# A change to a kernel

A Trainium2 kernel in raw Bass. Each change is traced through the code before it is run; then its result is given, and at the end why.

## The inputs

From the reference program:

~~~python
D_MODEL = 1024
BATCH = 1
SEQ = 256
DEPTH = 1
HEAD_DIM = 64
D_MIX = D_MODEL
GDN_HEADS = (D_MIX // 2) // HEAD_DIM
GDN_WIDTH = GDN_HEADS * HEAD_DIM
SWA_Q_HEADS = (D_MIX - GDN_WIDTH) // HEAD_DIM
SWA_KV_HEADS = 2
SWA_GROUP = SWA_Q_HEADS // SWA_KV_HEADS
SWA_WIDTH = SWA_Q_HEADS * HEAD_DIM
SWA_KV_WIDTH = SWA_KV_HEADS * HEAD_DIM
WINDOW = 128
CONV_WIDTH = 4
CHUNK = 64
D_FF = ((8 * D_MODEL // 3 + 255) // 256) * 256
PROJ_WIDTH = 4 * GDN_WIDTH + 2 * GDN_HEADS + SWA_WIDTH + 2 * SWA_KV_WIDTH
EPS = 1e-6
DEPTH_2 = 2
N_MIXERS = 2
N_HEADS = 16
HEAD_DIM_2 = D_MODEL // N_HEADS
CONV_WIDTH_2 = 3
BRANCHES = ((128, 1), (512, 4), (2048, 16))
NUM_BUCKETS = 32
MAX_DISTANCE = 2048
D_FF_2 = ((8 * D_MODEL // 3 + 255) // 256) * 256
NEG_INF = -1e30
_drawn_inputs = setup_inputs
def setup_inputs(seed=0):
    out = dict(first_inputs(seed))
    for name, value in second_inputs(seed + 1).items():
        if name != "x":
            out[name + "_2"] = value
    return out
def setup_inputs(seed=0):
    import zlib
    import numpy as np
    out = dict(_drawn_inputs(seed))
    spreads = {}
    factors = {'q_norm_w': 3.393, 'k_norm_w': 3.835, 'rel_bias_2': 3.025, 'sinks': 6.881}
    for name, (base, spread) in spreads.items():
        noise = np.random.default_rng([zlib.crc32(name.encode()), seed]).standard_normal(out[name].shape)
        drawn = base * np.exp(spread * noise) if base else spread * noise
        out[name] = __import__('jax').numpy.asarray(drawn.astype(out[name].dtype))
    for name, factor in factors.items():
        out[name] = (out[name] * factor).astype(out[name].dtype)
    return out
~~~

## The kernel

This version passes the check below. Parts that the changes do not touch are left out, as marked.

~~~python
from contextlib import ExitStack
import numpy as np
import concourse.bass as bass
from concourse import mybir
F32, F32R = mybir.dt.float32, mybir.dt.float32r
ALU, ACT, AX = mybir.AluOpType, mybir.ActivationFunctionType, mybir.AxisListType
P = 128
T = 256
TT = T // P
HALF = P // 2
D = 1024
KD = D // P
# ... lines 13 to 24 left out
W_IN, W_OUT = 0, 11
# ... lines 26 to 33 left out
MOD_AT = ((0, 8), (9, 1), (10, 1), (W_OUT, 2 + EARLY_BLOCKS), (W_OUT + 2, 2), (LOOP_W, 6 - EARLY_BLOCKS)) + tuple((FFN_BASE[0] + 3 * j + 2, 1) for j in (2, 3, 4, 5))
# ... lines 35 to 54 left out
    at, n = {}, 0
    for w in range(FFN_BASE[0]):
        n += 1
        at[w] = n
# ... lines 59 to 78 left out
    at = {w: w % 3 for w in range(FFN_BASE[0])}
# ... lines 80 to 87 left out
SLOT = slots()
FORMER = {w: max((v for v in range(w) if SLOT[v] == SLOT[w]), default=None) for w in range(N_WEIGHTS)}
CONSTS = dict(ident=P, headsel=2, ones=1, flip=P, tri=P, future=P, levels=(NEXP + 1) * P, alibi=384)
VECS = dict(c=8, norm1=8, norm2=8, mix0=8, mix1=8, ffn0=8, ffn1=8, final=8, b_ada=48, conv_w=48,
            conv_k=24, gdn_w=1, qn_w=1, kn_w=1, dt_bias=8, a_log=8, sinks=8)
def columns(spec):
    out, at = {}, 0
# ... lines 95 to 101 left out
BIG_LIST = [(n, "dve") for n in ("kb01", "kb23", "q01", "q23")] + [("eg", "act")] \
    + [(n, "dve") for n in ["v0", "v1", "kt"] + [f"{u}{gi}" for u in ("G", "kk", "qk") for gi in range(4)]
       + ["sk", "sq01", "sq23"]] + [(f"tr{gi}", "act") for gi in range(4)]
# ... lines 105 to 108 left out
class Semaphores:
    def __init__(self, new):
# ... lines 111 to 120 left out
        self.masks_loaded = new("masks_loaded")
        self.gab_loaded = new("gab_loaded")
        self.t5_loaded = new("t5_loaded")
        self.t5_stored = new("t5_stored")
        self.tables_loaded = new("tables_loaded")
# ... lines 126 to 131 stand in the diff
        self.dve_step = new("dve_step")
        self.act_step = new("act_step")
        self.hi_ready = new("hi_ready")
        self.lo_ready = new("lo_ready")
# ... lines 136 to 174 left out
        self.proj_evac = new("proj_evac")
# ... lines 176 to 220 left out
        self.o_rms = new("o_rms")
        self.o_rows = new("o_rows")
        self.o_gated = new("o_gated")
        self.o_hi_done = new("o_hi_done")
# ... lines 225 to 230 stand in the diff
        self.exp_ready = new("exp_ready")
        self.sums_inverted = new("sums_inverted")
        self.probs_ready = new("probs_ready")
        self.probs_first_ready = new("probs_first_ready")
# ... lines 235 to 238 left out
        self.pv_lo = new("pv_lo")
# ... lines 240 to 252 left out
def build(nc, stream, x_in, consts_in, vectors_in, gab_in, t5_onehot, t5_log, rel_bias, out):
    t5_scratch = nc.dram_tensor("t5_scratch", (16, 384), F32, kind="Internal")
    with ExitStack() as ctx:
# ... lines 256 to 284 left out
        sink2 = sb("sink2", [P, 8, 2])
        def normed(n):
            return [h_parts[:, at:at + KD * T].rearrange("p (k t) -> p k t", k=KD) for at in (H_SHIFT[n], H_SHIFT[n] + KD * T)]
        h_hi, h_lo = normed(0)
# ... lines 289 to 291 left out
        def vecs(name):
            a, b = V_AT[name]
            return vec[:, a:b]
# ... lines 295 to 325 left out
        flat = lambda b: b.rearrange("p a b -> p (a b)")
        mod_rows = [[inv_b[:, 1024 * i + 512 * u:1024 * i + 512 * u + 512] for u in range(2)] for i in range(2)]
        ada_raw = [flat(AT), flat(qkT), flat(X), flat(kqb[:, 0:8, :])]
        mod_accs = [None, flat(kqb[:, 0:8, :]), flat(kqb[:, 8:12, :]), None]
# ... lines 330 to 344 left out
        below_cols = flat(kqb[:, 8:12, :]).rearrange("p (g c) -> p g c", g=2)
# ... lines 346 to 368 left out
        along = flat(pT2[:, :, :])[:, 0:D]
        y_rows = flat(t5[:, :, :])[:, 0:TT * D].rearrange("p (t d) -> p t d", t=TT)
        mod_accs[3] = flat(sc2[:, :, :])[:, 0:BLOCK // 2]
        acc = ctx.enter_context(nc.psum_tensor("acc", [P, 2048], F32))
        A = [acc[:, 512 * i:512 * (i + 1)] for i in range(4)]
# ... lines 374 to 379 stand in the diff
        turn_banks = {2: Bs[2:4] + A[0:2], 3: A, 4: Bs[2:4] + Bs[0:2], 5: Bs[2:4] + A[0:2]}
        BIGB = [B[0], B[1], B[3], A[0]]
        def halves(block, l):
            if l % 2:
                return block[:, 0:HALF], block[:, HALF:P]
# ... lines 385 to 402 left out
        norm_scale = [a1[:, :], a2[:, :], vecs("mix0"), vecs("ffn0"), vecs("mix1"), vecs("ffn1"), vecs("final")]
        shift2 = mods[:, 24:32]
        gate1, gate2 = mods[:, 16:24], mods[:, 40:48]
        def pair_of(tiles, w):
            pair = tiles[SLOT[w] // 3][:, 0:2, :].rearrange("p two c -> p (two c)")
            return pair.rearrange("p (k two c) -> p k two c", k=KD, two=2)
        def pieces_of(tiles, w):
            if SLOT[w] == 2:
                return tiles[0][:, 2, :].rearrange("p (k c) -> p k c", k=KD)
            return pair_of(tiles, w)[:, :, SLOT[w] % 3, :]
# ... lines 413 to 418 left out
        def row_pieces(tiles, w, k, c):
            if SLOT[w] == 2:
                return tiles[0][:, 2, D * k + 512 * c:D * k + 512 * c + 512]
            return pieces_of(tiles, w)[:, 4 * k + 2 * c:4 * k + 2 * c + 2, :]
# ... lines 423 to 518 left out
        def _(act):
            steps = [0]
            def link(ins):
                steps[0] += 1
                ins.then_inc(s.act_step, 1)
                act.wait_ge(s.act_step, steps[0])
# ... lines 525 to 530 left out
            def hi(w):
                r = weight_load(w)
                act.wait_ge(raw_landed[r % RING], (r // RING + 1) * 16)
                if FORMER[w] is not None:
                    act.wait_ge(s.block_used, STEP[FORMER[w]])
                act.activation(high_of(w), raw_of(r), ACT.Copy).then_inc(s.hi_ready, 1)
            def squares(n):
                link(act.activation(root_tmp[:, :], ones, ACT.Sqrt))
                if n:
                    hi(FFN_BASE[0] + 1)
# ... lines 541 to 549 left out
            def row_copy(n):
                act.wait_ge(s.rstd_ready, ROWED.index(n) + 1)
                act.activation(rrow[:, :], B[3][:, 256:512], ACT.Copy).then_inc(s.row_copied, 1)
            def h_high(n, ks=range(KD)):
                for k in ks:
# ... lines 555 to 557 left out
                    else:
                        act.activation(normed(n)[0][:, k, :], nt[:, k, :], ACT.Copy).then_inc(s.h_hi_ready, 1)
            act.wait_ge(s.vectors_loaded, 16)
            act.wait_ge(s.pool_zeroed, 1)
            act.activation(c_columns[:, :, 0], vecs("c"), ACT.Silu).then_inc(s.c_act, 1)
            act.activation(c_act[:, :], vecs("c"), ACT.Silu).then_inc(s.c_act, 1)
# ... lines 564 to 566 left out
            def mod_rows_copy(half, u):
                act.wait_ge(s.ada_used, 4 * half + 2 * u + 2)
                act.activation(mod_rows[half][u], B[u][:, :], ACT.Copy).then_inc(s.rows_copied, 1)
# ... lines 570 to 572 left out
            for q in range(4):
                act.activation(high_of(0)[:, 2 * q:2 * q + 2, :], raw_of(r)[:, 2 * q:2 * q + 2, :], ACT.Copy).then_inc(s.first_hi, 1)
                if q == 1:
                    mod_rows_copy(0, 1)
            hi(1)
# ... lines 578 to 580 left out
            act.activation(gab_wh[:, :], gab_w[:, :], ACT.Copy).then_inc(s.gab_hi, 1)
# ... lines 582 to 591 left out
            for w in range(6):
                hi(w + 2)
# ... lines 594 to 598 left out
                act.activation(pad[:, :, 3:259], A[w % 4].rearrange("p (a b) -> p a b", a=2), ACT.Copy).then_inc(s.pad_ready, 1)
                if w:
                    feature(w - 1)
                if w == 0:
                    act.wait_ge(s.gab_product, 1)
                    act.activation(gabT, B[0][0:16, 0:T], ACT.Copy).then_inc(s.gab_copied, 1)
                if w == 2:
# ... lines 606 to 608 left out
                    act.activation(gt[:, 4, 0:8], vecs("a_log"), ACT.Exp).then_inc(s.gate_exp, 1)
# ... lines 610 to 612 left out
            def window_queries(w):
                act.wait_ge(s.block_used, w + 1)
                act.activation(qs[:, 2 * (w - 6):2 * (w - 6) + 2, :], two(A[w % 4]), ACT.Copy).then_inc(s.proj_evac, 1)
                act.activation(head_sq[w - 2], A[w % 4], ACT.Square).then_inc(s.head_squared, 1)
            def gates(w):
                act.wait_ge(s.block_used, w + 1)
                act.activation(zT[:, 2 * (w - 9):2 * (w - 9) + 2, :], two(A[w % 4]), ACT.Copy).then_inc(s.proj_evac, 1)
            hi(8)
# ... lines 621 to 624 left out
            hi(9)
# ... lines 626 to 628 left out
            hi(10)
            act.wait_ge(s.block_used, 9)
            act.activation(ks[:, :], A[0][:, 0:256], ACT.Copy).then_inc(s.proj_evac, 1)
            act.activation(swa_vT, A[0][:, 256:512], ACT.Copy).then_inc(s.proj_evac, 1)
# ... lines 633 to 637 left out
                act.activation(DT[:, gi, :], DT[:, gi, :], ACT.Exp).then_inc(s.d_ready, 1)
            act.wait_ge(s.head_inv, 2)
            act.activation(ss[:, 2, :], ss[:, 1, :], ACT.Sqrt).then_inc(s.head_rms, 1)
            gates(9)
# ... lines 642 to 647 stand in the diff
                act.wait_ge(s.negmax_ready, 2 * a + hhs[0] // 2 + 1 if a < 2 else a + 3)
                for hh in hhs:
                    for part, (c0, c1) in enumerate(((0, 256), (256, 384))):
                        act.activation(sc[:, hh, c0:c1], sc[:, hh, c0:c1], ACT.Exp,
                                       bias=st[:, 1, 2 * hh + part:2 * hh + part + 1],
                                       accum_out=st[:, 2, 2 * hh + part:2 * hh + part + 1]).then_inc(s.exp_ready, 1)
                if a < 2 and hhs[-1] == 3:
                    act.activation(st[:, 3, :], st[:, 3, :], ACT.Exp).then_inc(s.exp_ready, 1)
            def divide_first_block(a, sc):
                act.wait_ge(s.sums_inverted, a + 1)
                st = soft_of(a)
                for hh in range(4):
                    act.activation(sc[:, hh, 256:384], sc[:, hh, 256:384], ACT.Copy,
                                   scale=st[:, 5, 2 * hh + 1:2 * hh + 2]).then_inc(s.probs_first_ready, 1)
            def probs_copy(a, bank, pT):
                if a == 0:
                    act.wait_ge(s.row_scaled, 2)
                for hh in range(4):
                    act.wait_ge(s.ptrans_ready, 4 * a + hh + 1)
                    act.activation(pT[:, hh, :], bank[hh][:, 0:384], ACT.Copy).then_inc(s.ptrans_copied, 1)
            def pv_high(a, bank, dst):
                act.wait_ge(s.pv_ready, a + 1)
                act.activation(dst, bank.rearrange("p (a b) -> p a b", a=2), ACT.Copy).then_inc(s.pv_hi, 1)
            def compact_copy(l, p):
                act.wait_ge(s.xc_ready, 2 * (l - 1) + p + 1)
                act.activation(XC[:, p, :], B[2 + p][:, :], ACT.Copy).then_inc(s.xc_copied, 1)
            def below_copy(l, p):
                act.wait_ge(s.p_ready, 2 * (l - 1) + p + 1)
                act.activation(Pm[:, p, :], B[p][:, 0:256], ACT.Copy).then_inc(s.p_copied, 1)
            def corner_copy(p):
                act.wait_ge(s.p_ready, 2 * (NEXP - 1) + p + 1)
                act.activation(Pm6[p], B[p][HALF:P, :], ACT.Copy).then_inc(s.corner_copied, 1)
            def full_copy(n, gi, bank):
                act.wait_ge(s.xf_ready, n)
                act.activation(X[:, gi, :], bank[:, :], ACT.Copy).then_inc(s.xf_copied, 1)
            for gi in range(4):
                act.wait_ge(s.xtr_ready, gi + 1)
                act.activation(X[:, gi, :].rearrange("p (i lo hi) -> p i lo hi", lo=4, hi=32),
                               big(f"tr{gi}")[:, :].rearrange("p (i hi lo) -> p i lo hi", lo=4, hi=32), ACT.Copy).then_inc(s.x_copied, 1)
            for l in range(1, NEXP):
                for p in range(2):
                    compact_copy(l, p)
                    below_copy(l, p)
# ... lines 691 to 700 stand in the diff
                if l == 5:
                    probs_copy(0, A, pT1)
                    divide_first_block(1, sc_other)
                    pv_high(0, A[0], h_hi[:, 4:6, :])
# ... lines 705 to 710 left out
            hi(13)
            probs_copy(1, A, pT1)
            pv_high(1, A[0], h_hi[:, 6:8, :])
            act.wait_ge(s.u_ready, 1)
            act.activation(u0, B[0][:, :], ACT.Copy).then_inc(s.u_copied, 1)
            act.wait_ge(s.proj_evac, 6)
            act.activation(zT[:, :, :], zT[:, :, :], ACT.Silu).then_inc(s.gates_ready, 1)
            act.wait_ge(s.o0_ready, 1)
            for par in range(2):
                rows = slice(64 * par, 64 * par + 64)
                act.activation(oT[rows, :, 0:P], B[2 + par][rows, :].rearrange("p (a b) -> p a b", a=4), ACT.Copy).then_inc(s.o_copied, 1)
            act.wait_ge(s.vn_ready, 1)
            act.activation(vn, B[0][:, :], ACT.Copy).then_inc(s.vn_copied, 1)
            act.wait_ge(s.o1_ready, 1)
            for par in range(2):
                rows = slice(64 * par, 64 * par + 64)
                act.activation(oT[rows, :, P:T], B[par][rows, :].rearrange("p (a b) -> p a b", a=4), ACT.Copy).then_inc(s.o_copied, 1)
# ... lines 728 to 731 left out
            for i in range(2):
                act.wait_ge(s.o_gated, i + 1)
                act.activation(h_hi[:, 2 * i:2 * i + 2, :], oT[:, 2 * i:2 * i + 2, :], ACT.Copy).then_inc(s.o_hi_done, 1)
            hi(14)
            hi(15)
# ... lines 737 to 742 left out
            def hid_high(f, j):
                act.wait_ge(s.ht_ready, JF * f + j + 1)
                act.activation(hid_parts(j)[0].rearrange("p a b -> p (a b)"), B[2][:, :], ACT.Copy).then_inc(s.hid_hi_ready, 1)
            def spread(f, half):
                act.wait_ge(s.bc_ready, f + half + 1)
                act.activation(along[:, 512 * half:512 * half + 512], B[3][:, :], ACT.Copy).then_inc(s.bc_copied, 1)
# ... lines 749 to 764 left out
            def ffn(f, following):
# ... lines 766 to 771 left out
                for j in range(JF):
                    if j:
                        hi(down_block(f, j - 1))
                    if f == 0 or j:
                        hi(gate_block(f, j + 1) if j < JF - 1 else down_block(f, j))
                    if j == 0:
                        hi(gate_block(f, 1) + 1)
# ... lines 779 to 781 left out
                    if f + j == 0:
                        act.wait_ge(s.h_lo_ready, 8 * 2)
                        for i, (c, t) in enumerate(BY_FEATURES):
                            act.wait_ge(s.xt_psum, i + 1)
                            act.activation(xt[:, t, 512 * c:512 * c + 512], A[2 * c + t], ACT.Copy).then_inc(s.xt_copied, 1)
                    elif 0 < j < JF - 1:
                        hi(gate_block(f, j + 1) + 1)
                    elif j and following:
                        hi(following)
# ... lines 791 to 793 left out
                    if j == JF - 1 and following:
                        hi(following + 1)
                    if j:
                        hid_high(f, j)
                if following:
                    hi(following + 2)
            ffn(0, CONV_BASE)
            turn(2)
            for i in range(4):
                w = CONV_BASE + 3 * i
                if i == 0:
                    hi(w + 3)
                    row_copy(2)
                hi(w + 4)
                hi(w + 5)
                hi(w + 6)
                act.wait_ge(s.by_ready, i + 1)
                act.activation(o_hi[:, 2 * i:2 * i + 2, :], yb, ACT.Copy).then_inc(s.by_hi, 1)
            for w in range(FFN_BASE[1], FFN_BASE[1] + 3):
                hi(w)
# ... lines 814 to 816 left out
            for i in range(5):
                w, a = QKV_BASE + 3 * i, i + 1
                if i == 0:
                    hi(w + 3)
                    row_copy(4)
                if i < 4:
                    hi(w + 4)
                if i:
                    exps(a, sc2)
                if i == 4:
                    hi(FFN_BASE[2])
                    hi(FFN_BASE[2] + 1)
                if i < 4:
                    hi(w + 5)
                    hi(w + 6)
                    act.wait_ge(s.block_used, STEP[w + 2])
                    for t in range(TT):
                        act.activation(v2[:, i % 2, t, :], A[2][:, 256 * t:256 * t + 256], ACT.Copy, scale=rms[:, t:t + 1]).then_inc(s.v_scaled, 1)
# ... lines 835 to 837 left out
            hi(FFN_BASE[2] + 2)
# ... lines 839 to 844 left out
            def rows_copy(c):
                act.wait_ge(s.y_turned, c + 1)
                act.activation(stage[:, 4 * c:4 * c + 4, 0:P], final_bank(c, 0).rearrange("p (k c) -> p k c", k=4),
                               ACT.Copy).then_inc(s.staged_act, 1)
# ... lines 849 to 854 left out
            act.activation(lower, lower, ACT.Copy, scale=rms[:, 0:1]).then_inc(s.y_scaled, 1)
# ... lines 856 to 861 left out
        def _(dve):
            steps = [0]
            def link(ins):
                steps[0] += 1
                ins.then_inc(s.dve_step, 1)
                dve.wait_ge(s.dve_step, steps[0])
            def lo(w):
                dve.wait_ge(s.hi_ready, w)
                dve.tensor_tensor(low_of(w), raw_of(weight_load(w)), high_of(w), ALU.subtract).then_inc(s.lo_ready, 1)
            def accumulate(m):
                r = mod_load(m)
                part = max(i for i in range(4) if MOD_START[i] <= m)
                k = m - MOD_START[part]
                mod_acc = mod_accs[part]
                dve.wait_ge(raw_landed[r % RING], 16 * (r // RING + 1))
                if k:
                    dve.wait_ge(s.mod_accumulated, m - MOD_START[1])
                if part < 2:
                    new = mod_acc_first if k < FIRST_BLOCKS else mod_acc
                    old = mod_acc_first if k <= FIRST_BLOCKS else mod_acc
                    if k == 0:
                        dve.tensor_scalar(new, raw[:, r % RING, :], c_act[:, 0:1], None, ALU.mult).then_inc(s.mod_accumulated, 1)
                    else:
                        dve.scalar_tensor_tensor(out=new, in0=raw[:, r % RING, :], scalar=c_act[:, k:k + 1],
                                                 in1=old, op0=ALU.mult, op1=ALU.add).then_inc(s.mod_accumulated, 1)
                    return
                lower, upper = raw[:, r % RING, 0:BLOCK // 2], raw[:, r % RING, BLOCK // 2:]
                if k == 0:
                    link(dve.tensor_scalar(mod_acc, lower, c_act[:, 0:1], None, ALU.mult))
                else:
                    link(dve.scalar_tensor_tensor(out=mod_acc, in0=lower, scalar=c_act[:, 2 * k:2 * k + 1],
                                                  in1=mod_acc, op0=ALU.mult, op1=ALU.add))
                dve.scalar_tensor_tensor(out=mod_acc, in0=upper, scalar=c_act[:, 2 * k + 1:2 * k + 2],
                                         in1=mod_acc, op0=ALU.mult, op1=ALU.add).then_inc(s.mod_accumulated, 1)
            def modulation(part):
# ... lines 897 to 901 left out
                if part % 2 == 0:
                    link(ins)
                    ins = dve.scalar_tensor_tensor(out=a2[:, :], in0=mods[:, 32:40], scalar=1.0, in1=vecs("norm2"),
# ... lines 905 to 913 left out
            def first_low(k):
                dve.wait_ge(s.h_hi_ready, k + 1)
                dve.tensor_tensor(h_lo[:, k, :], nt[:, k, :], h_hi[:, k, :], ALU.subtract).then_inc(s.h_lo_ready, 1)
            def first_scales(half):
# ... lines 918 to 920 left out
                dve.tensor_tensor(a1[:, c], a1[:, c], vecs("norm1")[:, c], ALU.mult).then_inc(s.mod_ready, 1)
            def first_shifts(half):
                c, at = slice(4 * half, 4 * half + 4), 484 + 8 * half
                dve.wait_ge(s.rows_summed, 2 * half + 2)
                dve.tensor_tensor(mods[:, c], STAT[:, at:at + 4], vecs("b_ada")[:, c], ALU.add).then_inc(s.mod_ready, 1)
# ... lines 926 to 948 left out
                    if m == 0:
                        dve.wait_ge(s.mod_ready, 5)
                    dve.scalar_tensor_tensor(out=x[:, m, :], in0=acc[:, 256 * m:256 * m + 256], scalar=gate1[:, m:m + 1], in1=x[:, m, :],
                                             op0=ALU.mult, op1=ALU.add).then_inc(s.x_ready, 1)
# ... lines 953 to 960 stand in the diff
            for k in range(KD):
                dve.tensor_tensor(nt[:, k, :], x[:, k, :], B[3][:, 256:512], ALU.mult).then_inc(s.x_scaled, 1)
            def first_lows(quarters):
                r = weight_load(0)
# ... lines 965 to 978 left out
            lo(1)
# ... lines 980 to 988 left out
            for w in range(6):
# ... lines 990 to 994 left out
                lo(w + 2)
# ... lines 996 to 1018 left out
                if w == 1:
# ... lines 1020 to 1022 left out
                    link(dve.tensor_tensor(v8(gt[:, 6, :]), ga[:, :, 0:8],
                                           vecs("dt_bias").unsqueeze(1).broadcast_to([P, TT, 8]), ALU.add))
# ... lines 1025 to 1049 left out
            four = lambda b: b.rearrange("p (i c) -> p i c", i=4)
            lo(8)
            at = MOD_START[1]
            accumulate(at)
            at += 1
# ... lines 1055 to 1065 stand in the diff
            row_scale("kb01", kbT[:, 0:2, :], kT[:, 0:2, :])
            row_scale("kb23", kbT[:, 2:4, :], kT[:, 2:4, :])
            row_scale("q01", qT[:, 0:2, :], qT[:, 0:2, :])
            accumulate(at)
            at += 1
            lo(10)
            accumulate(at)
# ... lines 1073 to 1100 left out
            accumulate(at)
# ... lines 1102 to 1112 left out
            wait_big("sk")
            dve.wait_ge(s.proj_evac, 3)
            big_read("sk", dve.scalar_tensor_tensor(out=ks[:, :], in0=ks[:, :], scalar=vecs("kn_w"), in1=big("sk")[:, 0:256],
# ... lines 1116 to 1124 left out
            for _ in range(EARLY_BLOCKS):
                accumulate(at)
                at += 1
            lo(W_OUT)
            def softmax_max(a, bank, sc, hhs=range(4)):
                st = soft_of(a)
                for hh in hhs:
# ... lines 1132 to 1136 left out
                    else:
                        ins = dve.tensor_tensor(sc[:, hh, :], t5[:, 4 * (a - 2) + hh, :], bank[hh][:, 0:384], ALU.add)
                    ins.then_inc(s.scores_biased, 1)
                    dve.wait_ge(s.scores_biased, 4 * a + hh + 1)
                    for part, (c0, c1) in enumerate(((0, 256), (256, 384))):
# ... lines 1142 to 1148 stand in the diff
            def softmax_inverse(a):
                st = soft_of(a)
                dve.wait_ge(s.exp_ready, 8 * (a + 1) + min(a + 1, 2))
                if a < 2:
                    link(dve.tensor_tensor(st[:, 4, :], st[:, 2, :], st[:, 3, :], ALU.add))
# ... lines 1154 to 1164 left out
            def pv_low(a, bank, dst, high):
                dve.wait_ge(s.pv_hi, a + 1)
                dve.tensor_tensor(dst, bank.rearrange("p (a b) -> p a b", a=2), high, ALU.subtract).then_inc(s.pv_lo, 1)
            softmax_max(0, A, sc1, range(2))
            for l in range(1, NEXP):
# ... lines 1170 to 1187 left out
                if l == 4:
                    softmax_div(0, sc1)
                    lo(W_OUT + 1)
                if l == 5:
                    softmax_inverse(1)
                    softmax_div(1, sc_other)
# ... lines 1194 to 1206 stand in the diff
            dve.tensor_copy(S1, B[1][:, 0:256]).then_inc(s.s_copied, 1)
            accumulate(at)
            at += 1
            dve.wait_ge(s.r_ready, 1)
            v4 = lambda ap, par: ap.rearrange("p (i two e) -> p i two e", two=2, e=HD)[:, :, par, :]
# ... lines 1212 to 1214 left out
            for _ in range(OUTPUT_BLOCKS):
                accumulate(at)
# ... lines 1217 to 1220 left out
            for i in range(2):
                dve.wait_ge(s.o_rows, i + 1)
                o = oT[:, 2 * i:2 * i + 2, :]
                link(dve.scalar_tensor_tensor(out=o, in0=o, scalar=vecs("gdn_w"), in1=two(B[i]), op0=ALU.mult, op1=ALU.mult))
                dve.wait_ge(s.gates_ready, 1)
                dve.tensor_tensor(o, o, zT[:, 2 * i:2 * i + 2, :], ALU.mult).then_inc(s.o_gated, 1)
            for i in range(2):
                dve.wait_ge(s.o_hi_done, i + 1)
                dve.tensor_tensor(h_lo[:, 2 * i:2 * i + 2, :], oT[:, 2 * i:2 * i + 2, :], h_hi[:, 2 * i:2 * i + 2, :],
                                  ALU.subtract).then_inc(s.o_lo_done, 1)
            while at < MOD_START[3]:
                accumulate(at)
                at += 1
            lo(14)
            lo(15)
            modulation(1)
            lo(FFN_BASE[0] + 1)
# ... lines 1238 to 1287 left out
            def ffn(f, following):
# ... lines 1289 to 1294 left out
                for j in range(JF):
                    if j:
                        lo(down_block(f, j - 1))
                    if f == 0 and j in (2, 3, 4, 5):
                        accumulate(MOD_START[3] + j - 2)
                    if f == 0 or j:
                        lo(gate_block(f, j + 1) if j < JF - 1 else down_block(f, j))
                    if j == 0:
                        lo(gate_block(f, 1) + 1)
# ... lines 1304 to 1306 left out
                    if 0 < j < JF - 1:
                        lo(gate_block(f, j + 1) + 1)
                    elif j and following:
                        lo(following)
# ... lines 1311 to 1315 left out
                if following:
                    lo(following + 1)
# ... lines 1318 to 1320 left out
            for i in range(4):
                w = CONV_BASE + 3 * i
                if i == 0:
                    lo(w + 2)
                    lo(w + 3)
                    dve.wait_ge(s.row_copied, 1)
                    link(dve.tensor_tensor(rrow2[:, :], rrow[:, :], rrow[:, :], ALU.mult))
                lo(w + 4)
                dve.wait_ge(s.block_used, STEP[w + 1])
                link(dve.tensor_tensor(two(c_sb), two(conv_banks[i % 2][1]), both(rrow2[:, :]), ALU.mult))
                lo(w + 5)
# ... lines 1332 to 1347 left out
                lo(w + 6)
                dve.wait_ge(s.by_hi, i + 1)
                dve.tensor_tensor(o_lo[:, 2 * i:2 * i + 2, :], yb, o_hi[:, 2 * i:2 * i + 2, :], ALU.subtract).then_inc(s.by_lo, 1)
            for w in range(FFN_BASE[1], FFN_BASE[1] + 3):
                lo(w)
# ... lines 1353 to 1357 left out
            for i in range(5):
# ... lines 1359 to 1361 left out
                if i < 4:
                    if i == 0:
                        lo(w + 2)
                        lo(w + 3)
                        dve.wait_ge(s.row_copied, 2)
                        link(dve.tensor_scalar(back(rrow2[:, :], TT), rrow[:, :].rearrange("p (n c) -> p n c", n=TT), HD ** -0.5, None, ALU.mult))
                    lo(w + 4)
# ... lines 1369 to 1372 left out
                    lo(w + 5)
# ... lines 1374 to 1376 left out
                if i == 4:
                    lo(FFN_BASE[2])
                    lo(FFN_BASE[2] + 1)
                if i < 4:
                    dve.wait_ge(s.block_used, STEP[w + 1])
                    dve.tensor_tensor(k2[:, i % 2, :, :], two(A[1]), both(rrow[:, :]), ALU.mult).then_inc(s.qk_scaled, 1)
                    lo(w + 6)
                if i:
                    pv_low(a, A[3] if i < 4 else Bs[0], o_lo[:, 2 * i - 2:2 * i, :], o_hi[:, 2 * i - 2:2 * i, :])
            lo(FFN_BASE[2] + 2)
# ... lines 1387 to 1423 left out
        def _(pe):
# ... lines 1425 to 1431 left out
            def three(o, wh, wl, xh, xl, first, last):
                mm(o, wh, xh, first, False)
                mm(o, wh, xl, False, False)
                return mm(o, wl, xh, False, last)
            def column_half(w, bank, ks, after_one=None):
# ... lines 1437 to 1440 left out
                for k in ks:
# ... lines 1442 to 1448 left out
                    for mt in range(2):
                        c = slice(P * mt, P * mt + P)
                        ins = three(bank[:, 256 * mt:256 * mt + 256], wh[:, k, c], wl[:, k, c], h_hi[:, k, :], h_lo[:, k, :],
# ... lines 1452 to 1454 left out
            def column_block(w, bank, n=None, halfway=None, between=None, ahead=2):
# ... lines 1456 to 1460 left out
                for k, mt in order:
# ... lines 1462 to 1468 left out
                    ins = three(bank[:, 256 * mt:256 * mt + 256], wh[:, k, c], wl[:, k, c], h_hi[:, k, :], h_lo[:, k, :],
                                k == 0 and mt == 0, k == KD - 1)
                ins.then_inc(s.block_used, 1)
            def row_block(w, oh_, ol_, k0, first=False, n=None, tiles=range(KD)):
                pe.wait_ge(s.lo_ready, w + 1)
                wh, wl = high_of(w), low_of(w)
                for m in tiles:
                    c = slice(P * (m % 2), P * (m % 2) + P)
                    for k in range(2):
                        ins = three(acc[:, 256 * m:256 * m + 256], wh[:, 4 * k + m // 2, c], wl[:, 4 * k + m // 2, c],
                                    oh_[:, k0 + k, :], ol_[:, k0 + k, :], first and k == 0 and m % 2 == 0, False)
                    if n is not None and m % 2 and m < KD - 1:
                        ins.then_inc(s.acc_tile_done, 1)
                    if n is not None and m in (5, 6):
                        square_sums(n, 2 * m - 10)
                        square_sums(n, 2 * m - 9)
                if tiles[-1] == KD - 1:
                    ins.then_inc(s.block_used, 1)
            def token_rows(w, oh_, ol_, k0, banks, order=BY_FEATURES, first=False, r=None, halfway=None, before_last=None):
                pe.wait_ge(s.lo_ready, w + 1)
                for i, (c, t) in enumerate(order):
# ... lines 1490 to 1495 left out
                    for k in range(2):
                        oh, ol = oh_[:, k0 + k, tok], ol_[:, k0 + k, tok]
                        wh, wl = row_pieces((w_hi, w_hi2), w, k, c), row_pieces((w_lo, w_lo2), w, k, c)
                        mm(bank, oh, wh, first and k == 0, False)
# ... lines 1500 to 1572 left out
            def head_sums(src, tiles, col, width):
                for t in range(TT):
                    for i in range(tiles):
# ... lines 1576 to 1578 left out
            def wait_bank(w):
# ... lines 1580 to 1582 left out
                elif v >= 6:
                    pe.wait_ge(s.proj_evac, v - 5)
# ... lines 1585 to 1590 left out
            for w in range(6):
                project(w)
                if w == 0:
                    pe.wait_ge(s.gab_lo, 1)
                    for k in range(KD):
                        a, b = gab_wh[:, 16 * k:16 * k + 16], gab_wl[:, 16 * k:16 * k + 16]
                        ins = three(B[0][0:16, 0:T], a, b, h_hi[:, k, :], h_lo[:, k, :], k == 0, k == KD - 1)
# ... lines 1598 to 1625 left out
            def rows(name, coef, tiles, rhs=ident, tts=range(TT), width=T):
                before(name)
                for i, tile in enumerate(tiles):
# ... lines 1629 to 1690 left out
            pe.wait_ge(s.proj_evac, 4)
# ... lines 1692 to 1698 left out
            rows("sk", sat, (4,))
# ... lines 1700 to 1705 left out
                for i in range(4):
                    ins = pe.transpose(big(f"tr{gi}")[:, P * i:P * i + P], XT[:, gi, P * i:P * i + P], ident)
                ins.then_inc(s.xtr_ready, 1)
            def scores(a, bank, q, k):
                for b in range(2):
                    for hh in (2 * b, 2 * b + 1):
                        if a == 1:
                            pe.wait_ge(s.scores_biased, hh + 1)
                        elif a > 0:
                            pe.wait_ge(s.ptrans_copied, 4 * a - 4 + hh + 1)
                    for own in (True, False):
                        for hh in (2 * b, 2 * b + 1):
                            r = slice(64 * (hh % 2), 64 * (hh % 2) + 64)
                            if own:
                                mm(bank[hh][:, 0:256], q(b)[r, P:T], k(b)[r, 0:T], True, True)
                            else:
                                mm(bank[hh][:, 256:384], q(b)[r, 0:P], k(b)[r, 0:P], True, True).then_inc(s.scores_ready, 1)
            def transposes(a, bank, sc, perm):
                for hh in range(4):
                    pe.wait_ge(s.probs_ready, 4 * a + hh + 1)
                    if a < 2:
                        pe.wait_ge(s.probs_first_ready, 4 * a + hh + 1)
                    if a == 0:
                        pe.wait_ge(s.scores_biased, 4 + hh + 1)
                    elif a == 1 and hh == 0:
                        pe.wait_ge(s.pv_lo, 1)
                    for i in range(3):
                        ins = pe.transpose(bank[hh][:, P * i:P * i + P], sc[:, hh, P * i:P * i + P], perm)
                    ins.then_inc(s.ptrans_ready, 1)
            def values(a, bank, pT, v, out=None):
                out = bank[0] if out is None else out
                if a > 2:
                    pe.wait_ge(s.pv_lo, a)
# ... lines 1739 to 1746 left out
                ins.then_inc(s.pv_ready, 1)
            swa_q = lambda a: (lambda i: qs[:, 2 * a + i, :])
            swa_k = lambda i: ks[:, :]
            swa_v = lambda t, hh: vs[:, t, 64 * (hh % 2):64 * (hh % 2) + 64]
            pe.wait_ge(s.big_read_dve, big_reads(BIG_INDEX["sq23"], "dve"))
            pe.wait_ge(s.v_ready, 1)
            pe.wait_ge(s.proj_evac, 6)
            scores(0, A, swa_q(0), swa_k)
            def chosen_rows(p):
                for par in range(2):
                    src = XT[:, 2 * p:2 * p + 2, :].rearrange("p g (i two c) -> p (g i) two c", two=2, c=P)[:, :, par, :]
                    ins = mm(B[2 + p][HALF * par:HALF * par + HALF, :].rearrange("p (q c) -> p q c", c=P),
                             second_ident[:, :], src, True, True)
                ins.then_inc(s.xc_ready, 1)
# ... lines 1761 to 1838 left out
            values(1, A, pT1, swa_v)
            pe.wait_ge(s.xt_ready, 4 + 1)
            inv_of = lambda h, t: X[:, 2 * t + h % 2, P * (h // 2):P * (h // 2) + P]
            qk_of = lambda h, t: qkT[:, 2 * t + h % 2, P * (h // 2):P * (h // 2) + P]
            for h in range(8):
# ... lines 1844 to 1851 stand in the diff
                e = slice(HD * h, HD * h + HD)
                ins = mm(B[1][r, HD * (h // 2):HD * (h // 2) + HD], kd[:, e], u0[:, e], True, True)
            ins.then_inc(s.s_ready, 1)
            pe.wait_ge(s.xt_ready, 4 + 2)
            for h in range(8):
                r = slice(64 * (h % 2), 64 * (h % 2) + 64)
                ins = mm(B[2 + h % 2][r, P * (h // 2):P * (h // 2) + P], u0[:, HD * h:HD * h + HD], qk_of(h, 0), True, True)
            ins.then_inc(s.o0_ready, 1)
            pe.wait_ge(s.s_copied, 1)
            for i in range(4):
                for par in range(2):
# ... lines 1863 to 1875 stand in the diff
                i = h // 2
                mm(B[h % 2][r, P * i:P * i + P], vn[:, HD * h:HD * h + HD], qk_of(h, 1), h < 2, False)
            for h in range(8):
                r = slice(64 * (h % 2), 64 * (h % 2) + 64)
                i = h // 2
                ins = mm(B[h % 2][r, P * i:P * i + P], S1[r, HD * i:HD * i + HD], qdT[r, i, :], False, True)
            ins.then_inc(s.o1_ready, 1)
            row_block(W_OUT + 1, h_hi, h_lo, 6, tiles=range(0, 4))
# ... lines 1884 to 1888 left out
            row_block(W_OUT + 1, h_hi, h_lo, 6, tiles=range(4, 6))
# ... lines 1890 to 1898 left out
            row_block(W_OUT + 1, h_hi, h_lo, 6, tiles=range(6, 8))
            modulation(1, range(8))
            pe.wait_ge(s.o_lo_done, 1)
            row_block(W_OUT + 2, h_hi, h_lo, 0)
            modulation(1, range(8, 16))
            pe.wait_ge(s.o_lo_done, 2)
            row_block(W_OUT + 3, h_hi, h_lo, 2, n=1, tiles=range(3))
            modulation(2, range(8))
            row_block(W_OUT + 3, h_hi, h_lo, 2, n=1, tiles=range(3, KD))
# ... lines 1908 to 1939 left out
            def spread(f, half):
# ... lines 1941 to 1944 left out
                v = gate2 if f == 0 else vecs("final")
# ... lines 1946 to 1949 left out
            def ffn(f):
# ... lines 1951 to 1960 left out
                for j in range(1, JF):
# ... lines 1962 to 1972 left out
                    token_rows(down_block(f, j - 1), *hid_parts(j - 1), 0, A, first=j == 1, halfway=lambda: turn_hid(f, j))
# ... lines 1974 to 1984 left out
            for i in range(4):
# ... lines 1986 to 1988 left out
                token_rows(CONV_OUT + i, o_hi, o_lo, 2 * i, Bs, first=i == 0, r=2 if i == 3 else None,
# ... lines 1990 to 1994 left out
            for i in range(5):
# ... lines 1996 to 1999 left out
                if i < 4:
# ... lines 2001 to 2007 left out
                    for t in range(TT):
                        tok = slice(P * t, P * t + P)
                        for k in range(KD):
                            ins = three(A[2][:, 256 * t:256 * t + 256], h_hi[:, k, tok], h_lo[:, k, tok], wh[:, k, :], wl[:, k, :],
                                        k == 0 and t == 0, k == KD - 1)
                    ins.then_inc(s.block_used, 1)
                else:
                    pe.wait_ge(s.v_scaled, TT * i)
                    token_rows(ATT_OUT, o_hi, o_lo, 0, A, first=True, before_last=lambda: pe.wait_ge(s.pv_lo, 5))
# ... lines 2017 to 2021 left out
            pe.wait_ge(s.pv_lo, 6)
# ... lines 2023 to 2069 left out
def lay_out(v):
# ... lines 2071 to 2078 left out
    pair = np.concatenate([np.concatenate([r(64) + 64 * j, r(64) + 64 * (4 + j)]) for j in range(4)])
    starts = [512, 768, 0, 256, 1024, 1280, 1536, 1792]
    w = [cols(w_in, r(a, a + 256)) for a in starts]
    w += [cols(w_in, 2064 + pair[0:256]), cols(w_in, 2064 + pair[256:512]), cols(w_in, r(2576, 2832))]
    w += [rows(w_out, 512 + pair[0:256]), rows(w_out, 512 + pair[256:512]), rows(w_out, r(256)), rows(w_out, r(256, 512))]
# ... lines 2084 to 2106 left out
        k, at = n - MOD_START[part], MOD_COLS[part]
# ... lines 2108 to 2125 left out
    put("sinks", v["sinks"][0][[2 * a + hh // 2 + 4 * (hh % 2) for a in range(2) for hh in range(4)]][None, :])
# ... lines 2127 to 2148 left out
~~~

## The check

Each version is built for the chip and then run in the instruction-level simulator with its race detector on. The run must end, and the outputs must be finite and agree with the reference within bounds. A version can fail by a data race, a semaphore race, a deadlock, NaN or inf, wrong values, a read of memory that it has not written, or a refusal by the build. The simulator fills memory that was never written with NaN and refuses most reads of bytes that still belong to an earlier tile. The race detector takes semaphore waits and drains, with what follows from them, as order. Queue order serves between TensorE's matmuls and transposes, except in the row-tile case below; on another engine it does not order a compute instruction's write after an earlier compute instruction's read, whatever the distance. It also counts as data races, when nothing orders them, two engines on one PSUM bank and 32-partition quadrant, reads included; two matmuls from different row tiles of one tiling mode into one bank and quadrant; and two Pool instructions in which different Q7 cores both read or both write the same 16 partitions, the cores being counted from each operand's start partition. A wait on an engine's compute instruction covers its earlier compute instructions. Most reads of SBUF or PSUM bytes last written under another tensor's name are refused, padding included.

## Change 1, to the kernel above

~~~diff
--- before.py
+++ after.py
@@ -126,6 +126,7 @@
         self.out_stored = new("out_stored")
         self.pool_zeroed = new("pool_zeroed")
         self.c_act = new("c_act")
+        self.sinks_doubled = new("sinks_doubled")
         self.mod_accumulated = new("mod_accumulated")
         self.mod_summed = new("mod_summed")
         self.mod_ready = new("mod_ready")
@@ -225,6 +226,7 @@
         self.o_lo_done = new("o_lo_done")
         self.v_transposed = new("v_transposed")
         self.v_ready = new("v_ready")
+        self.sinks_placed = new("sinks_placed")
         self.scores_ready = new("scores_ready")
         self.scores_biased = new("scores_biased")
         self.negmax_ready = new("negmax_ready")
@@ -374,6 +376,7 @@
         B = [ctx.enter_context(nc.psum_tensor(f"bank{i}", [P, 512], F32)) for i in range(4, 8)]
         STAT = B[2]
         mod_bank = [STAT, B[3], B[2], B[3]]
+        sink_psum = A[3][:, 384:400]
         conv_banks = [[b[:, :] for b in B[0:3]], A[0:3]]
         Bs = [b[:, :] for b in B]
         acc_of = [None, A, Bs, A, A, A]
@@ -642,6 +645,8 @@
             hi(11)
             act.wait_ge(s.v_transposed, 1)
             act.activation(vs[:, :, :].rearrange("p t c -> p (t c)"), A[3][:, 0:T], ACT.Copy).then_inc(s.v_ready, 1)
+            act.wait_ge(s.sinks_doubled, 2)
+            act.activation(sink_psum, flat(sink2[:, :, :]), ACT.Copy).then_inc(s.sinks_placed, 1)
             gates(10)
             def exps(a, sc, hhs=range(4)):
                 st = soft_of(a)
@@ -691,10 +696,10 @@
                 if l == 1:
                     exps(0, sc1, range(2))
                 if l == 2:
+                    hi(12)
                     exps(0, sc1, range(2, 4))
                 if l == 3:
                     exps(1, sc_other, range(2))
-                    hi(12)
                 if l == 4:
                     divide_first_block(0, sc1)
                     exps(1, sc_other, range(2, 4))
@@ -953,8 +958,8 @@
             dve.wait_ge(s.vectors_loaded, 16)
             dve.wait_ge(s.c_act, 2)
             link(dve.tensor_scalar(qk_w[:, :], vecs("qn_w"), HD ** -0.5, None, ALU.mult))
-            link(dve.tensor_copy(sink2[:, :, 0], vecs("sinks")))
-            link(dve.tensor_copy(sink2[:, :, 1], vecs("sinks")))
+            dve.tensor_copy(sink2[:, :, 0], vecs("sinks")).then_inc(s.sinks_doubled, 1)
+            dve.tensor_copy(sink2[:, :, 1], vecs("sinks")).then_inc(s.sinks_doubled, 1)
             link(dve.tensor_scalar(b_scale[:, :], vecs("b_ada")[:, 8:16], 1.0, None, ALU.add))
             inverse_mean(0)
             dve.wait_ge(s.rstd_ready, 1)
@@ -1055,11 +1060,11 @@
             dve.wait_ge(s.head_sums, 1)
             link(dve.tensor_scalar(hs[:, 0, :], STAT[:, 64:96], EPS, None, ALU.add))
             dve.reciprocal(hs[:, 1, :], hs[:, 0, :]).then_inc(s.head_inv, 1)
-            lo(9)
             hsv = hs[:, 2, :].rearrange("p (t c) -> p t c", t=TT)
             dve.wait_ge(s.head_rms, 1)
             dve.tensor_tensor(v8(coefk[:, :]), v8(beta[:, :]), hsv[:, :, 0:8], ALU.mult).then_inc(s.coef_ready, 1)
             dve.tensor_scalar(v8(coefq[:, :]), hsv[:, :, 8:16], HD ** -0.5, None, ALU.mult).then_inc(s.coef_ready, 1)
+            lo(9)
             def row_scale(name, dst, src):
                 wait_big(name)
                 big_read(name, dve.tensor_tensor(dst, src, two(big(name)), ALU.mult))
@@ -1142,7 +1147,8 @@
                         link(dve.tensor_reduce(st[:, 0, 2 * hh + part:2 * hh + part + 1], sc[:, hh, c0:c1], AX.X, ALU.max))
                 c = slice(2 * hhs[0], 2 * hhs[-1] + 2)
                 if a < 2:
-                    sk = sink2[:, 4 * a + hhs[0]:4 * a + hhs[-1] + 1, :].rearrange("p h t -> p (h t)")
+                    dve.wait_ge(s.sinks_placed, 1)
+                    sk = sink_psum[:, 8 * a + 2 * hhs[0]:8 * a + 2 * hhs[-1] + 2]
                     link(dve.tensor_tensor(st[:, 0, c], st[:, 0, c], sk, ALU.max))
                     link(dve.tensor_tensor(st[:, 3, c], sk, st[:, 0, c], ALU.subtract))
                 dve.tensor_scalar(st[:, 1, c], st[:, 0, c], -1.0, None, ALU.mult).then_inc(s.negmax_ready, 1)
@@ -1194,13 +1200,13 @@
                     accumulate(at)
                     at += 1
                     pv_low(0, A[0], h_lo[:, 4:6, :], h_hi[:, 4:6, :])
+                    accumulate(at)
+                    at += 1
             for p in range(2):
                 dve.wait_ge(s.qt_ready, 2 * (NEXP - 1) + p + 1)
                 corner = X[0:HALF, 2 * p:2 * p + 2, :].rearrange("p g (i c) -> p (g i) c", c=P)[:, :, HALF:P]
                 dve.tensor_tensor(corner, corner, B[2 + p][0:HALF, :].rearrange("p (q c) -> p q c", c=HALF),
                                   ALU.subtract).then_inc(s.xt_ready, 1)
-            accumulate(at)
-            at += 1
             pv_low(1, A[0], h_lo[:, 6:8, :], h_hi[:, 6:8, :])
             lo(W_OUT + 2)
             dve.wait_ge(s.s_ready, 1)
@@ -1844,8 +1850,7 @@
                 e = slice(HD * h, HD * h + HD)
                 ins = by_halves(B[0][:, e], inv_of(h, 0), vb[:, 0, e], True, True)
             ins.then_inc(s.u_ready, 1)
-            pe.wait_ge(s.pv_lo, 2)
-            row_block(W_OUT, h_hi, h_lo, 4, first=True, tiles=range(0, 3))
+            row_block(W_OUT, h_hi, h_lo, 4, first=True, tiles=(2, 3, 4))
             pe.wait_ge(s.u_copied, 1)
             for h in range(8):
                 r = slice(64 * (h % 2), 64 * (h % 2) + 64)
@@ -1863,13 +1868,14 @@
                     r = slice(64 * par, 64 * par + 64)
                     ins = mm(B[par][:, HD * i:HD * i + HD], kbgT[r, i, :], S1[r, HD * i:HD * i + HD], True, True)
             ins.then_inc(s.r_ready, 1)
-            row_block(W_OUT, h_hi, h_lo, 4, first=True, tiles=range(3, 6))
+            pe.wait_ge(s.pv_lo, 2)
+            row_block(W_OUT, h_hi, h_lo, 4, first=True, tiles=(5, 0, 1))
             pe.wait_ge(s.r_done, 2)
             for h in range(8):
                 e = slice(HD * h, HD * h + HD)
                 ins = by_halves(B[0][:, e], inv_of(h, 1), r1[:, e], True, True)
             ins.then_inc(s.vn_ready, 1)
-            row_block(W_OUT, h_hi, h_lo, 4, first=True, tiles=range(6, 8))
+            row_block(W_OUT, h_hi, h_lo, 4, first=True, tiles=(6, 7))
             pe.wait_ge(s.vn_copied, 1)
             for h in range(8):
                 r = slice(64 * (h % 2), 64 * (h % 2) + 64)
~~~

### Trace

1. Hunks in order.
 - Semaphores `sinks_doubled` and `sinks_placed` are new.
 - `sink_psum = A[3][:, 384:400]` is a 16-column view of an existing PSUM bank.
 - ACT waits for `sinks_doubled` 2 and copies `sink2` into `sink_psum`, incrementing `sinks_placed`, between the `vs` copy and `gates(10)`.
 - `hi(12)` moves from `l == 3` to `l == 2`.
 - The two `sink2` copies on DVE lose `link` and increment `sinks_doubled`.
 - `lo(9)` moves below the two `coef_ready` writes.
 - `softmax_max` takes `sk` from `sink_psum` after waiting for `sinks_placed`.
 - One `accumulate` moves from after the corner loop into the end of the loop body, after `pv_low(0, ...)`.
 - PE visits the W_OUT tiles as (2,3,4), (5,0,1), (6,7), and the wait for `pv_lo` 2 moves to before the second group.

2. Row tiles. Does the new order break the accumulate bits? `first and k == 0 and m % 2 == 0` puts `first_mm` on even m only, and tile m lies in bank m // 2. Bank 1 gets 2 then 3, bank 2 gets 4 then 5, bank 0 gets 0 then 1, bank 3 gets 6 then 7. The even tile comes first every time, so the odd tile finds clear bits. `tiles[-1] == KD - 1` holds only for (6, 7), so `block_used` still rises once.

3. The moved `pv_lo` wait. Tiles 2, 3, 4 read `h_hi` and `h_lo` rows 4 and 5, which `pv_high(0)` and `pv_low(0)` write. `transposes(1)` already has `pe.wait_ge(s.pv_lo, 1)` at hh == 0, and `values(1)` consumes its product. That closes the operands. `pv_high(1)` and `pv_low(1)` read bank A[0], which tiles 0 and 1 overwrite; the wait for 2 now stands before (5, 0, 1). Closed. Tiles 2 to 4 use A[1] and A[2], whose last reader is `probs_copy(1, A, pT1)`. The lines in `values` that should wait for those copies are left out.

4. `hi(12)`. Blocks below the FFN use slot w % 3, so `FORMER[12]` is 9 and the wait is for `block_used` 10. `gates(10)`, earlier on ACT, already waited for 11. The raw load of 12 follows that of 11; DVE consumes 11 and the earlier loads before its loop. The order of `hi_ready` stays 11, 12, 13. No cycle appears.

5. `lo(9)`. Can the wait for `head_rms` now block something that `head_rms` needs? ACT reaches `head_rms` 1 before `hi(9)`, `hi(10)`, the evacuation of block 8 and the `DT` exponentials. `FORMER[10]` is 7, so `hi(10)` does not need block 9. The load of 10 comes two loads after that of 9; `RING` and the waits of the `DT` lines are left out. Nothing printed shows a cycle.

6. The moved `accumulate`. It stays between `lo(12)` and `lo(13)`, matching `(W_OUT + 2, 2)` in `MOD_AT`, so load order and `mod_accumulated` order hold. Its output is either `mod_acc_first` or `kqb[:, 0:8, :]`; `FIRST_BLOCKS` and the last readers of `kqb` are left out, so nothing can be concluded there.

7. `sink2` and the ACT write. ACT waits for `sinks_doubled` 2, so both copies have landed. fp32 into PSUM is a legal ScalarE write. PE's earlier work on A[3] ended with `v_transposed`. PE waits for `v_ready` 1, which is raised before the new write, but also for `proj_evac` 6. The increments are 2 for blocks 6 and 7, 2 for block 8, 1 each for 9 and 10, so the sixth is in `gates(10)`, after the sink copy on the same queue. The wait covers it, so `scores(0)` cannot meet the write.

8. Does the data survive the scores? `scores` writes columns 0:256 and 256:384 of `bank[hh]`, leaving 384:400 alone. The Trainium skill's PSUM page states that `first_mm` clears bits over the bank and not data. So the sinks are kept, and the values are right.

9. The read of `sink_psum`. DVE takes it as the only PSUM tensor input of each instruction, so the operand is legal. But it lies in A[3] for every pair of heads, where formerly `sink2` was in SBUF. Is PE off bank A[3] whenever DVE reads it? The first call is `softmax_max(0, A, sc1, range(2))`. It handles hh 0 and 1, then reads columns 0:4 of `sink_psum`.

10. PE runs `scores(0)` as b = 0, then b = 1. For b = 0 the two own products go to A[0] and A[1], then the two first-block products raise `scores_ready` to 1 and 2. For b = 1, own products go to A[2] and A[3], then the first-block products to A[2] and A[3] with increments 3 and 4. For a == 0 the guards `if a == 1` and `elif a > 0` both fail, so PE does not wait for DVE between b = 0 and b = 1. The exact `scores_ready` wait in `softmax_max` is left out; the split into head pairs and the per-head increments fit a wait for hh + 1, which leaves DVE past 2 while PE still writes A[3].

11. A second place does not rest on that wait. `softmax_max(0, ..., range(2, 4))` raises `scores_biased` to 4 at hh 3, then does the reductions, then reads `sink_psum`. `scores(1)` for hh = 3 waits only for `scores_biased` 4, then writes `A[3][:, 0:256]`. The bias increment precedes the sink reads on DVE, so that wait does not cover them. In the former code DVE had finished with A[3] at the bias add, which is why that wait sufficed.

12. Are the columns being disjoint a defence? No: the Trainium skill's PSUM page says that a TensorE write and a VectorE access to one bank and quadrant collide even at disjoint columns. All 128 partitions are read, so every quadrant meets. `sinks_placed` orders only the ACT write before the reads, and no semaphore from these DVE reads is awaited by the printed score writes.

13. Weighing. The tile order, the waits of steps 3 and 4 and the ACT placement close. The DVE reads of `sink_psum` share bank A[3] with PE's unguarded score matmuls, at heads 2 and 3 of `scores(0)` and again at `scores(1)`. Deadlock by `lo(9)` is only possible through unseen lines. The expected failure is a PSUM bank conflict reported as a data race, before any output is compared.

Verdict before the run: it fails with a data race (chance of passing: 8 in 100).

### Result

The version failed with a data race.

~~~text
PsumBankConflict: PSUM bank conflict (core 0): DVE READ(acc) and the earlier PE WRITE(acc) both use PSUM bank 3, partitions 0-31, and nothing orders them: the earlier instruction is PE instruction #848 and engine DVE is only synchronized with PE instructions through #844.
Prior Instruction I-4291 :  PE Matmult out=[dt.float32@acc_set+1792:[[2048, 128], [1, 128]]] in=[dt.float32@ks_set+16384:[[256, 64], [1, 128]], dt.float32@qs_set+65792:[[1024, 64], [1, 128]]] start_tensor_calc=True stop_tensor_calc=True tile_size=(64, 128) tile_position=(64, 0)  update:S[scores_ready]++1
Current Instruction I-2079 : DVE TensorTensor wait:S[sinks_placed]>=1 out=[dt.float32@soft_set:[[48, 128], [1, 4]]] in=[dt.float32@soft_set:[[48, 128], [1, 4]], dt.float32@acc_set+1920:[[2048, 128], [1, 4]]] op=AluOpType.max  update:S[dve_step]++1
~~~

## Trying a fix

Steps 10 to 12 found it: PE #848, the fourth `scores_ready` increment, writes bank 3 while DVE, synchronized through #844, reads `sink_psum`. Repair: DVE waits for each set's four scores; PE's next bank-3 writes, in `scores(1)` and `transposes(0)`, wait for `negmax_ready` 2 and 4.

~~~diff
--- before.py
+++ after.py
@@ -1149,4 +1149,5 @@
                 if a < 2:
                     dve.wait_ge(s.sinks_placed, 1)
+                    dve.wait_ge(s.scores_ready, 4 * a + 4)
                     sk = sink_psum[:, 8 * a + 2 * hhs[0]:8 * a + 2 * hhs[-1] + 2]
                     link(dve.tensor_tensor(st[:, 0, c], st[:, 0, c], sk, ALU.max))
@@ -1718,4 +1719,6 @@
                         if a == 1:
                             pe.wait_ge(s.scores_biased, hh + 1)
+                            if hh == 3:
+                                pe.wait_ge(s.negmax_ready, 2)
                         elif a > 0:
                             pe.wait_ge(s.ptrans_copied, 4 * a - 4 + hh + 1)
@@ -1734,4 +1737,6 @@
                     if a == 0:
                         pe.wait_ge(s.scores_biased, 4 + hh + 1)
+                        if hh == 3:
+                            pe.wait_ge(s.negmax_ready, 4)
                     elif a == 1 and hh == 0:
                         pe.wait_ge(s.pv_lo, 1)
~~~

Each sink read now follows all four heads' score products, and PE returns to bank 3 only after the last sink read of the former set. No cycle appears: `scores(0)` has no DVE waits inside, and `scores(1)` needs only the first set's maxima. The remaining risks are a left-out use of bank 3 between the two score sets, and a second fault in the moved blocks or tile order. Chance of passing: 77 in 100.

The patched version passed the check.

The pass bears out the cause and the order of bank 3. No run tested a wait alone, and the patched version was not run on a chip. The patch cures the fault and keeps the sinks in PSUM. It gives up finishing the maxima of heads 0 and 1 while PE still scores heads 2 and 3. For the second pair of heads the new DVE wait is likely redundant.

## Why change 1 failed

The deciding rule is the check's: two engines on one PSUM bank and quadrant need an order, reads included. Before the change `sink2` lay in SBUF, so DVE left each score bank at its bias add and `scores_biased` covered it.

A chip would be harmed if the accesses coincide: the Trainium skill's PSUM page says a TensorE write and VectorE read there raise `PSUM_COLLISION` and mostly return wrong data. Not run.

The trace in hindsight. The forecast of failure was right. Step 10 decided it, and the message agrees with the wait that it could only infer.

One detail of step 13 is false: head 2 of `scores(0)` writes A[2], so only head 3 meets the sinks in A[3]. The second fault, in step 11, is not shown by the failing run. The patched version does not have it, since `scores(1)` waits there for `negmax_ready` 2.

Steps 3, 5, 6 and 10 rested on left-out lines. The failing run settles 10. The patched version keeps the tile order, the place of `lo(9)` and the moved `accumulate`, and its pass shows neither a race nor a deadlock from them.

To carry over. When an operand moves from SBUF into spare columns of a PSUM bank, check every access to it against every access by another engine to that bank and quadrant, earlier and later. An old wait orders the other engine's later access only if its signal comes with the new read or after it.
